# A change to a kernel

A Trainium2 kernel in raw Bass. Each change is traced through the code before it is run; then its result is given, and at the end why.

## The inputs

From the reference program:

~~~python
D_MODEL = 1024
BATCH = 1
SEQ = 512
DEPTH = 1
N_META = 16
GRID_W = 64
NA_WIN_ROWS = 8
NA_WIN_COLS = 16
NA_HEADS = 8
NA_HEAD_DIM = 64
NA_WIDTH = NA_HEADS * NA_HEAD_DIM
GLA_HEADS = 4
GLA_DK = 64
GLA_DV = 128
GLA_KW = GLA_HEADS * GLA_DK
GLA_VW = GLA_HEADS * GLA_DV
GLA_GATE_RANK = 16
GLA_GATE_TAU = 16.0
GLA_CHUNK = 64
MIX_WIDTH = NA_WIDTH + GLA_VW
IN_COLS = 3 * NA_WIDTH + 2 * GLA_KW + 2 * GLA_VW + 2 * GLA_GATE_RANK
D_FF = 2816
CONV_W = 3
RMS_EPS = 1e-6
HEAD_DIM = 64
ATTN_Q_HEADS = D_MODEL // (2 * HEAD_DIM)
ATTN_KV_HEADS = ATTN_Q_HEADS // 4
ATTN_GROUP = ATTN_Q_HEADS // ATTN_KV_HEADS
ATTN_WIDTH = ATTN_Q_HEADS * HEAD_DIM
KV_WIDTH = ATTN_KV_HEADS * HEAD_DIM
WINDOW = 128
BLOCK = 128
ROPE_THETA = 500000.0
ROT_DIM = HEAD_DIM // 4
RWKV_HEADS = D_MODEL // (2 * HEAD_DIM)
RWKV_WIDTH = RWKV_HEADS * HEAD_DIM
DECAY_RANK = 64
ICLR_RANK = 64
GATE_RANK = 128
N_BRANCH = 2
D_FF_2 = 4 * D_MODEL
PLE_DIM = 256
NORM_EPS = 1e-6
GN_EPS = 64e-5
O_Q = 0
def setup_inputs(seed=0):
    out = dict(first_inputs(seed))
    for name, value in second_inputs(seed + 1).items():
        if name != "x":
            out[name + "_2"] = value
    return out
def setup_inputs(seed=0):
    import zlib
    import numpy as np
    out = dict(_drawn_inputs(seed))
    spreads = {}
    factors = {'ffn_conv_b': 3.225,
     'norm_mix_2': 3.439,
     'q_norm_2': 8.0,
     'k_norm_2': 8.0,
     'sink_2': 8.0,
     'w2_2': 6.412,
     'k_k_2': 38.4,
     'k_a_2': 4.629,
     'lnx_w_2': 43.816,
     'lnx_b_2': 64.0,
     'norm_ple_2': 200.0,
     'norm_ffn_2': 8.0,
     'p_2': 6.623,
     'w_ple_gate_2': 8.0,
     'w_ple_2': 6.61}
    for name, (base, spread) in spreads.items():
        noise = np.random.default_rng([zlib.crc32(name.encode()), seed]).standard_normal(out[name].shape)
        drawn = base * np.exp(spread * noise) if base else spread * noise
        out[name] = __import__('jax').numpy.asarray(drawn.astype(out[name].dtype))
    for name, factor in factors.items():
        out[name] = (out[name] * factor).astype(out[name].dtype)
    return out
~~~

## The kernel

This version passes the check below. Parts that the changes do not touch are left out, as marked.

~~~python
import numpy as np
import concourse.bass as bass
from concourse import mybir
from contextlib import ExitStack
F32 = mybir.dt.float32
F32R = mybir.dt.float32r
U8 = mybir.dt.uint8
ALU = mybir.AluOpType
ACT = mybir.ActivationFunctionType
X = mybir.AxisListType.X
P = 128
D = 1024
KT = D // P
META = 16
GRID = 512
L = META + GRID
HALF = L // 2
NEAR = GRID + 2
SLOT = 256
EPS = 1e-6
# ... lines 21 to 26 left out
CH = 64
GATE_RANK = 16
DFF = 2816
FT = DFF // P
D_FF2 = 4096
HD = 64
NB = GRID // P
# ... lines 34 to 41 left out
for _name, _n in (("mix_pre", 8), ("na_gain", 4), ("gla_gain", 1), ("mix_post", 8), ("ffn_pre", 8),
                  ("ffn_post", 8), ("conv_b", 44), ("conv_w0", 44), ("conv_w1", 44), ("conv_w2", 44),
                  ("mix2", 8), ("mu", 14), ("w0", 8), ("a0", 8), ("k_k", 4), ("k_a", 4), ("r_k", 8),
                  ("lnx_w", 4), ("lnx_b", 4), ("ffn2", 8), ("ple", 8)):
# ... lines 46 to 50 left out
for _name, _n in (("ident", P), ("ones", P), ("head_ones", P), ("le", P), ("gt", P), ("ge", P), ("lt", P),
# ... lines 52 to 63 left out
def shape_constants():
# ... lines 65 to 74 left out
    put("ones", 1.0)
# ... lines 76 to 82 left out
    for at, first, count in ((1, 0, 3), (0, 0, 2), (3, 2, 2)):
# ... lines 84 to 107 left out
        self.n0, self.c0, self.count, self.tiles, self.before = n0, c0, count, tiles, before
# ... lines 109 to 117 left out
class Ring:
    def __init__(self, ctx, nc, tag):
        def sem(name):
            return nc.alloc_semaphore(f"{tag}_{name}")
        def sb(name, dt):
            return ctx.enter_context(nc.sbuf_tensor(f"{tag}_{name}", [P, 2, KT * SLOT], dt))
        self.raw, self.hi, self.lo = sb("w_raw", F32), sb("w_hi", F32R), sb("w_lo", F32R)
# ... lines 125 to 127 left out
        self.tile_done = sem("tile_done")
        self.tile_free = sem("tile_free")
        self.phases = []
    def phase(self, count, tiles=2):
        before = self.phases[-1] if self.phases else None
# ... lines 133 to 137 left out
def each_slot(eng, ph, body):
    def peeled(j):
        body(j, (ph.n0 + j) // 2, (ph.n0 + j) % 2)
    head = 2 + ph.n0 % 2
    pairs = (ph.count - head - 1) // 2
    if pairs < 2:
        for j in range(ph.count):
            peeled(j)
        return
    for j in range(head):
        peeled(j)
    with eng.Fori(0, pairs) as i:
        for r in range(2):
            body(head + 2 * i + r, (ph.n0 + head) // 2 + i, r)
    for j in range(head + 2 * pairs, ph.count):
        peeled(j)
def load_phase(sp, R, ph, src, size=KT * SLOT):
# ... lines 155 to 158 left out
    each_slot(sp, ph, load)
def hi_slot(act, nc, R, q, r, free, size=KT * SLOT):
    act.wait_ge(R.loaded[r], 16 * q + 16)
    if free is not None:
        act.wait_ge(R.tile_done, free)
    nc.scalar.activation(R.hi[:, r, 0:size], R.raw[:, r, 0:size], ACT.Copy).then_inc(R.hi_done, 1)
# ... lines 165 to 168 left out
def lo_slot(dve, nc, R, q, r, size=KT * SLOT):
    dve.wait_ge(R.hi_done, 2 * q + r + 1)
    nc.vector.tensor_tensor(R.lo[:, r, 0:size], R.raw[:, r, 0:size], R.hi[:, r, 0:size].bitcast(F32),
                            ALU.subtract).then_inc(R.split, 1)
def lo_next(dve, nc, R, ph, j, q, r):
    if isinstance(j, int) and j == ph.count - 1 and not ph.more:
        return
    lo_slot(dve, nc, R, q + r, 1 - r)
def three_pass(nc, out, w_hi, w_lo, u_hi, u_lo, start, stop):
    nc.tensor.matmul(out, w_hi, u_hi, start=start, stop=False)
    nc.tensor.matmul(out, w_lo, u_hi, start=False, stop=False)
    return nc.tensor.matmul(out, w_hi, u_lo, start=False, stop=stop)
def slots_in(R):
    return R.phases[-1].n0 + R.phases[-1].count
def hi_ahead(act, nc, R, ph, j, q, r):
    if isinstance(j, int) and ph.n0 + j + 2 >= slots_in(R):
        return
    hi_slot(act, nc, R, q + 1, r, ph.done(j))
def lo_ahead(dve, nc, R, ph, j, q, r):
# ... lines 188 to 194 stand in the diff
        t = ph.tiles * j + m
        if past(j, (len(outs) + ph.tiles - 1) // ph.tiles) or (isinstance(t, int) and t >= len(outs)):
            pe.wait_ge(R.tile_free, ph.c0 + t - len(outs) + 1)
        elif m == 0 and isinstance(j, int) and j == 0 and ph.c0:
            pe.wait_ge(R.tile_free, ph.c0)
        for part, (out, tok) in enumerate(outs[place]):
            for k, row in enumerate(rows):
                if ready and part == 0 and isinstance(t, int) and t == 0:
                    pe.wait_ge(ready[0], ready[1] + k + 1)
                at = k * cols + m * P
# ... lines 205 to 210 stand in the diff
            act.wait_ge(loaded[k // 2], 16)
        if k >= 2:
            act.wait_ge(free, k - 1)
        nc.scalar.activation(sq[:, k % 2, 0:tokens], x[:, k, :], ACT.Square).then_inc(squared, 1)
def norm_sum(pe, nc, ones, sq, squared, summed, outs):
    for k in range(KT):
        pe.wait_ge(squared, k + 1)
        for out, tok in outs:
            last = nc.tensor.matmul(out, ones, sq[:, k % 2, tok], start=k == 0, stop=k == KT - 1)
        last.then_inc(summed, 1)
def add_squares(pool, nc, sq, total, squared, added, n=0, count=KT - 1):
# ... lines 222 to 228 stand in the diff
def sum_tokens(pe, nc, C, out, sq, n, groups, start, stop):
    for j in range(groups):
        last = nc.tensor.matmul(out[0:n, j:j + 1], sq[:, n * j:n * j + n], C("ones")[:, 0:1], start=start and j == 0, stop=stop and j == groups - 1)
    return last
def spread_tokens(pe, nc, C, outs, diag, n, groups):
    for j in range(groups):
        out = outs[j * len(outs) // groups]
        c0 = n * (j % (groups // len(outs)))
        last = nc.tensor.matmul(out[:, c0:c0 + n], C("ones")[0:n, :], diag[0:n, j, :], start=True, stop=True)
    return last
def on_diagonal(dve, nc, C, diag, values, n, groups):
    return nc.vector.tensor_tensor(diag[0:n], C("ident")[0:n, 0:n].unsqueeze(1).broadcast_to([n, groups, n]),
                                   values.unsqueeze(2).broadcast_to([n, groups, n]), ALU.mult)
def ahead_hi(act, nc, R, n, free):
    if n < slots_in(R):
        hi_slot(act, nc, R, n // 2, n % 2, free)
# ... lines 245 to 247 left out
def mixer_block(nc, io, C, PV, h, block, R, phases, u_hi, u_lo, acc):
    with ExitStack() as ctx:
        def sem(name):
            return nc.alloc_semaphore(f"m_{name}")
        def sb(name, shape, dt=F32):
            return ctx.enter_context(nc.sbuf_tensor(f"m_{name}", shape, dt))
        def gain(name, k=0):
            at = PARAMS[name][0] + k
            return PV[:, at:at + 1]
# ... lines 257 to 262 left out
        tmp = sb("tmp", [P, 2, 512])
# ... lines 264 to 270 left out
        bank = ctx.enter_context(nc.psum_tensor("m_bank", [P, 8, 512], F32))
# ... lines 272 to 277 left out
        sq = flat[:, 0:2 * L].rearrange("p (a b) -> p a b", a=2)
        unit, rs = flat[:, 2 * L:3 * L], flat[:, 3 * L:4 * L]
# ... lines 280 to 285 left out
        diag = state_flat[:, 0:5 * P].rearrange("p (a b) -> p a b", a=5)
        s = at_flat[:, 0:2 * ROW].rearrange("p (a b) -> p a b", a=2)
        pt = tmp[:].rearrange("p a b -> p (a b)")[:, 0:6 * P].rearrange("p (a b) -> p a b", a=2)
# ... lines 289 to 296 left out
        sq_sum = vg[:, 4, 0:L]
# ... lines 298 to 300 left out
        rows = lambda half, n: slice(64 * half, 64 * half + min(n, CH))
# ... lines 302 to 307 left out
        cut = META + GRID // 2
# ... lines 309 to 312 left out
        squared, summed, std_done, rs_done = sem("squared"), sem("summed"), sem("std_done"), sem("rs_done")
        normed, u_hi_done, u_done, const_loaded = sem("normed"), sem("u_hi_done"), sem("u_done"), sem("const_loaded")
# ... lines 315 to 325 left out
        s_done, s_read, mx_done, p_done, r_done = (sem(x) for x in ("s_done", "s_read", "mx_done", "p_done", "r_done"))
# ... lines 327 to 332 left out
        p_squared, sq_added = sem("p_squared"), sem("sq_added")
# ... lines 334 to 339 left out
        points += [(("scan", 0), 70)] + [(("states", t), 10) for t in range(5)] + [(("norm", 0), 50)]
# ... lines 341 to 343 left out
        for name, count in points:
# ... lines 345 to 356 left out
        def sum_heads(dve, t):
            n = size[t]
            dve.wait_ge(osq, t + 1)
            nc.vector.tensor_reduce(ssq[0:n, t, :], tmp[0:n, t % 2, :].rearrange("p (a b) -> p a b", a=4), X, ALU.add).then_inc(osq_sum, 1)
# ... lines 361 to 406 left out
        def _(pool):
# ... lines 408 to 419 left out
            add_squares(pool, nc, psq, sq_sum, p_squared, sq_added)
        @block.tensor
        def _(pe):
# ... lines 423 to 427 left out
            for k in range(KT):
                pe.wait_ge(u_done, k + 1)
                for r, c0, n, b in first_tiles:
# ... lines 431 to 434 left out
                    if k == KT - 1:
                        last.then_inc(R.tile_done, 1)
            pe.wait_ge(R.split, fm_gla.n0 + 2)
            for m in range(2):
# ... lines 439 to 445 left out
                last.then_inc(R.tile_done, 1)
            def token_tile(out, r, t):
                n, tk = size[t], tok[t]
                for k in range(KT):
# ... lines 450 to 455 left out
                    if k == KT - 1:
                        last.then_inc(R.tile_done, 1)
# ... lines 458 to 477 left out
            def products():
                for g in range(TILES):
                    n, m = slot_at(g)
                    r = n % 2
                    if m == 0:
                        pe.wait_ge(R.split, n + 1)
                    if g < FM:
                        pe.wait_ge(R.tile_free, fm_na.c0 + g)
                        for k in range(KT):
                            w = slice(k * SLOT + m * P, k * SLOT + m * P + P)
                            for left, right in ((R.hi, u_hi), (R.lo, u_hi), (R.hi, u_lo)):
                                start, stop = k == 0 and left is R.hi and right is u_hi, k == KT - 1 and right is u_lo
                                nc.tensor.matmul(bank[:, 6, 0:cut], left[:, r, w], right[:, k, 0:cut], start=start, stop=stop)
                                yield
                                last = nc.tensor.matmul(bank[:, 7, 0:GRID // 2], left[:, r, w], right[:, k, cut:L], start=start, stop=stop)
                                if stop:
                                    last.then_inc(R.tile_done, 1)
                                yield
                    else:
                        pe.wait_ge(R.tile_free, fm_na.c0 + (g if g == FM else g - 1))
                        yield from token_tile(bank[0:size[m], 6 + g % 2, 0:SLOT], r, m)
# ... lines 499 to 592 left out
            def half_products():
                for g in range(KT):
# ... lines 595 to 603 left out
                    for k in range(4):
                        c0 = 1024 * (m // 2) + k * SLOT + (m % 2) * P
                        for left, right in ((R.hi, u_hi), (R.lo, u_hi), (R.hi, u_lo)):
                            start, stop = k == 0 and left is R.hi and right is u_hi, k == 3 and right is u_lo
                            for i in range(2):
                                last = nc.tensor.matmul(bank[:, 6 + i, 0:HALF], left[:, r, c0:c0 + P], right[:, 4 + k, halves[i]],
                                                        start=start, stop=stop)
                                if stop and i == 1:
                                    last.then_inc(R.tile_done, 1)
# ... lines 613 to 634 left out
            def turn(i):
                count = near(i // NA_H)[1]
                pe.wait_ge(p_done, i + 1)
# ... lines 638 to 647 left out
            def values(i):
# ... lines 649 to 655 left out
                cols = slice(P * (hh // 2), P * (hh // 2) + P)
# ... lines 657 to 711 left out
        def _(act):
# ... lines 713 to 719 left out
            nc.scalar.activation(unit.rearrange("p (a b) -> p a b", a=2), bank[:, 4:6, 0:HALF], ACT.Sqrt,
                                 scale=1.0 / D, bias=EPS).then_inc(std_done, 1)
# ... lines 722 to 772 left out
            for t in range(5):
# ... lines 774 to 780 left out
                nc.scalar.activation(e_end[0:n, :, :].rearrange("p a b -> p (a b)"), bank[0:n, 3, :], ACT.Exp,
                                     scale=1.0 / 16).then_inc(e_done, 1)
# ... lines 783 to 814 left out
            def read_o(i):
# ... lines 816 to 820 left out
                nc.scalar.activation(gbuf(t)[:, hh // 2, c0:c0 + 64], bank[:, b, P + c0:P + c0 + 64], ACT.Copy,
                                     scale=rden[:, i:i + 1]).then_inc(o_read, 1)
# ... lines 823 to 874 left out
            for t in range(5):
                act.wait_ge(ot_done, t + 1)
                for f in range(4):
                    nc.scalar.activation(mixed_of(u_hi, f, t), turned_of(t, f), ACT.Copy,
                                         scale=gain("na_gain", f)).then_inc(mix_hi, 1)
# ... lines 880 to 888 left out
        def _(dve):
# ... lines 890 to 941 left out
            for t in range(5):
# ... lines 943 to 947 left out
                for d in range(2):
# ... lines 949 to 954 left out
                    cols = slice(min(n, CH) - 1, n, CH) if d == 0 else slice(0, n, CH)
# ... lines 956 to 1096 left out
def ffn_block(nc, io, C, PV, h, rms, block, R, into, out, groups, u_hi, u_lo, acc, before):
    with ExitStack() as ctx:
        def sem(name):
            return nc.alloc_semaphore(f"f_{name}")
        def sb(name, shape, dt=F32):
            return ctx.enter_context(nc.sbuf_tensor(f"f_{name}", shape, dt))
# ... lines 1103 to 1105 left out
        y_hi, y_lo = sb("y_hi", [P, 9, GRID], F32R), sb("y_lo", [P, 9, GRID], F32R)
        h_sq = sb("h_sq", [P, 2, L])
        T, TG = L // 6, 6
        diag = sb("diag", [P, TG, T])
        stat = sb("stat", [P, 2, TG])
# ... lines 1111 to 1113 left out
        bank = ctx.enter_context(nc.psum_tensor("f_bank", [P, 8, 512], F32))
        sq = c[:, 0, :, 0:GRID]
        sum_x = acc[:, :, 0:GRID]
        sq_sum = a[:, 0, 0, 0:GRID]
        sq_added = sem("sq_added")
        part = NEAR // 2
        halves = [slice(L - NEAR - 1, L - part), slice(L - part - 1, L)]
        outs = [[(bank[:, 2 * t + i, 0:part + 1], halves[i]) for i in range(2)] for t in range(4)]
# ... lines 1122 to 1126 left out
        u_hi_done, u_done, h_squared, h_summed = (sem(x) for x in ("u_hi_done", "u_done", "h_squared", "h_summed"))
        tok_sum, tok_std, tok_rs, tok_diag, row_done, row_read, centre = (
            sem(x) for x in ("tok_sum", "tok_std", "tok_rs", "tok_diag", "row_done", "row_read", "centre"))
        edges, convd, gelu_done, y_made, y_hi_done, y_done, acc_done = (
            sem(x) for x in ("edges", "convd", "gelu_done", "y_made", "y_hi_done", "y_done", "acc_done"))
        psquared, scaled, added = (sem(x) for x in ("psquared", "scaled", "added"))
# ... lines 1133 to 1185 left out
        def _(act):
# ... lines 1187 to 1200 left out
            def hidden(ph, t0, j, q, r):
                t = t0 + j
                for m in range(2):
# ... lines 1204 to 1206 left out
                    nc.scalar.activation(c[:, r, m, :], a[:, r, m, 0:NEAR], ACT.Identity,
                                         scale=column("conv_w1", FT * m + t), bias=column("conv_b", FT * m + t)).then_inc(centre, 1)
# ... lines 1209 to 1297 left out
def attention_block(nc, io, C, PV, h, zr, attn_t, stage, gate_pre, rms, block, R, qkv, mixed, gates, u_hi, u_lo, acc, before):
    with ExitStack() as ctx:
        def sem(name):
            return nc.alloc_semaphore(f"a_{name}")
        def sb(name, shape, dt=F32):
            return ctx.enter_context(nc.sbuf_tensor(f"a_{name}", shape, dt))
        def gain(name, k=0):
            at = PARAMS[name][0] + k
            return PV[:, at:at + 1]
        x = h[:, :, META:L]
        u_hi, u_lo = u_hi[:, :, 0:GRID], u_lo[:, :, 0:GRID]
        tmp = acc[:, :, 0:GRID]
# ... lines 1310 to 1322 left out
        bank = ctx.enter_context(nc.psum_tensor("a_bank", [P, 8, 512], F32))
        row_rs = rms[:, META:L]
        flat = lambda a: a.rearrange("p a b -> p (a b)")
        diag = flat(s[:])[:, 0:GRID].rearrange("p (a b) -> p a b", a=NB)
# ... lines 1327 to 1332 left out
        scaled, added, u_hi_done, u_done, x_squared, x_summed = (
            sem(x_) for x_ in ("scaled", "added", "u_hi_done", "u_done", "x_squared", "x_summed"))
        tok_sum, tok_std, tok_rs, tok_diag, row_done, row_read = (
            sem(x_) for x_ in ("tok_sum", "tok_std", "tok_rs", "tok_diag", "row_done", "row_read"))
# ... lines 1337 to 1340 left out
        s_done, s_read, s_sink, mx_done, p_done, r_done, t_done, pt_copied, o_done, o_read, ta, ta_read = (
# ... lines 1342 to 1381 left out
        def _(pe):
# ... lines 1383 to 1416 left out
            def products():
                for g in range(TILES):
                    m, r = g % 2, side_of(g)
                    if m == 0:
                        pe.wait_ge(R.split, mixed.n0 + g // 2 + 1)
                    pe.wait_ge(R.tile_free, mixed.c0 + max(g - 1, 0))
                    for k in range(KT):
                        at = k * SLOT + m * P
                        w_hi, w_lo = R.hi[:, r, at:at + P], R.lo[:, r, at:at + P]
                        nc.tensor.matmul(tile_bank(g), w_hi, u_hi[:, k, :], start=k == 0, stop=False)
                        yield
                        nc.tensor.matmul(tile_bank(g), w_lo, u_hi[:, k, :], start=False, stop=False)
                        yield
                        last = nc.tensor.matmul(tile_bank(g), w_hi, u_lo[:, k, :], start=False, stop=k == KT - 1)
                        if k == KT - 1:
                            last.then_inc(R.tile_done, 1)
                        yield
# ... lines 1434 to 1503 left out
        def _(act):
# ... lines 1505 to 1514 left out
            def qkv_slot(j, q, r):
                if j == 0:
                    act.wait_ge(tok_rs, 2)
                for t in range(NB):
                    act.wait_ge(R.tile_done, qkv.c0 + NB * j + t + 1)
                    nc.scalar.activation(tok[:, t, SLOT * j:SLOT * j + SLOT], bank[:, 4 + t, 0:SLOT], ACT.Copy,
                                         scale=pre[:, t:t + 1]).then_inc(R.tile_free, 1)
# ... lines 1522 to 1553 left out
            def read_o(i):
# ... lines 1555 to 1558 left out
                nc.scalar.activation(tok[:, n, hh * HD:hh * HD + HD], bank[:, 2 + i % 2, at:at + HD], ACT.Copy,
                                     scale=rden[:, i:i + 1]).then_inc(o_read, 1)
# ... lines 1561 to 1692 left out
def rwkv_block(nc, io, C, PV, zr, rw_t):
    with ExitStack() as ctx:
        def sem(name):
            return nc.alloc_semaphore(f"r_{name}")
        def sb(name, shape, dt=F32):
            return ctx.enter_context(nc.sbuf_tensor(f"r_{name}", shape, dt))
# ... lines 1699 to 1710 left out
        sg, rate, cum, before = (sb(n, [P, GRID]) for n in ("sg", "rate", "cum", "before"))
# ... lines 1712 to 1726 left out
        stat = reset[:, 0:16 * NB].rearrange("p (a b c) -> p a b c", a=2, b=NB)
        bank = ctx.enter_context(nc.psum_tensor("r_bank", [P, 8, 512], F32))
# ... lines 1729 to 1733 left out
        side_done, side_read, summed, c_done, e_done, kd1, kd_done, tt_done, bonus_done = (
            sem(n) for n in ("side_done", "side_read", "summed", "c_done", "e_done", "kd1", "kd_done", "tt_done", "bonus_done"))
        a_done, a_read, x_init, z_done, z_read, p_done, x_done, pt_done, xt_done = (
# ... lines 1737 to 1778 left out
        def _(pe):
# ... lines 1780 to 1812 left out
            def attention(u):
# ... lines 1814 to 1817 left out
                def products(left, right, b, at, hh, half, out):
                    for t in range(NB):
                        for h, f, o in zip(hh, half, out):
                            tk = slice(P * t + CH * f, P * t + CH * f + CH)
                            last = nc.tensor.matmul(bank[o, b + h, at + t * CH:at + t * CH + CH], left[hp(h), d, tk],
                                                    right[hp(h), d, tk], start=True, stop=True)
                    return last
# ... lines 1825 to 1845 left out
            def level_products(u, k):
                if k == 1:
                    pe.wait_ge(a_read, 6 * u + 3)
                else:
                    pe.wait_ge(x_done, (NX - 1) * u + k - 1)
                block_products(lambda hh, half, t: bank[swap(hh, half), 4 + hh, t * CH:t * CH + CH],
                               lambda hh, half, t: ab_t[hp(half), hh, t, :], lambda hh, half, t: x[hp(half), hh, t, :]).then_inc(z_done, 1)
            def update(u, k):
# ... lines 1854 to 1858 left out
                if k < NX:
                    block_products(lambda hh, half, t: bank[hp(half), 2 + hh, t * CH:t * CH + CH],
                                   lambda hh, half, t: x_t[swap(hh, half), hh, t, :],
                                   lambda hh, half, t: z[swap(hh, half), hh, t, :]).then_inc(p_done, 1)
# ... lines 1863 to 1983 left out
        def _(act):
            def rates(u):
# ... lines 1986 to 1990 left out
                nc.scalar.activation(sg[:], bank[:, 6 + n % 2, :], ACT.Tanh, scale=0.5, bias=half_w0[:, 4 * d + fi:4 * d + fi + 1]).then_inc(side_read, 1)
                act.wait_ge(side_done, n + 2)
                nc.scalar.activation(rate[:], bank[:, 7 - n % 2, :], ACT.Tanh, scale=0.5, bias=half_a0[:, 4 * d + fi:4 * d + fi + 1]).then_inc(side_read, 1)
                act.wait_ge(side_read, n + 1)
                nc.scalar.activation(sg[:], sg[:], ACT.Identity, scale=0.5, bias=0.5).then_inc(sg_done, 1)
            def decays(u):
                act.wait_ge(c_done, u + 1)
                nc.scalar.activation(e_neg[:], cum[:], ACT.Exp, scale=KAPPA).then_inc(e_done, 1)
                nc.scalar.activation(e_pos[:], cum[:], ACT.Exp, scale=-KAPPA).then_inc(e_done, 1)
                nc.scalar.activation(before[:], before[:], ACT.Exp, scale=-KAPPA).then_inc(e_done, 1)
# ... lines 2001 to 2031 left out
            for fi in range(RW_FI):
                if fi >= 2:
                    act.wait_ge(ksum, fi - 1)
                nc.scalar.activation(bz[:, fi % 2, :], zr[:, K_ + fi, :], ACT.Square, scale=column("k_k", fi)).then_inc(sqk, 1)
            for fi in range(RW_FI):
                act.wait_ge(ksum, fi + 1)
                nc.scalar.activation(rw_t[:, fi, :], bank[:, fi, :], ACT.Sqrt).then_inc(kstd, 1)
# ... lines 2039 to 2041 left out
            nc.scalar.activation(zr[:, 13, :], zr[:, 13, :], ACT.Tanh, scale=0.5).then_inc(gate_tanh, 1)
            act.wait_ge(gate_tanh, 1)
            nc.scalar.activation(zr[:, 13, :], zr[:, 13, :], ACT.Identity, scale=0.5, bias=0.5).then_inc(gate_sig, 1)
# ... lines 2045 to 2068 left out
            for t in range(NB):
# ... lines 2070 to 2072 left out
                nc.scalar.activation(tiles(bz[:, t % 2, :]), zr[:, V_:V_ + RW_FI, t * P:t * P + P], ACT.Square).then_inc(ysq, 1)
            act.wait_ge(var, NB)
            nc.scalar.activation(stat[:, 1], stat[:, 1], ACT.Sqrt, scale=1.0 / HD, bias=GN_EPS).then_inc(gstd, 1)
            for fi in range(RW_FI):
# ... lines 2077 to 2079 left out
                nc.scalar.activation(bz[:, fi % 2, :], bank[:, 6 + fi % 2, :], ACT.Identity, scale=column("lnx_w", fi),
                                     bias=column("lnx_b", fi)).then_inc(scaled, 1)
        @block.vector
        def _(dve):
            def sums(u):
                fi, d = unit(u)
                dve.wait_ge(sg_done, u + 1)
                if u:
                    dve.wait_ge(e_done, 3 * u)
                nc.vector.tensor_tensor_scan(cum[:], reset[:], sg[:], 0.0, ALU.mult, ALU.add).then_inc(summed, 1)
            def decay_sums(u):
                fi, d = unit(u)
                dve.wait_ge(summed, 3 * fi + d + 1)
                if d == 0:
                    nc.vector.tensor_tensor(before[:], cum[:], sg[:], ALU.subtract).then_inc(c_done, 1)
                else:
                    total = chunked(cum[:])[:, :, CH - 1:CH].broadcast_to([P, NCH, CH])
                    nc.vector.tensor_tensor(chunked(before[:]), total, chunked(cum[:]), ALU.subtract).then_inc(summed, 1)
                    dve.wait_ge(summed, 3 * fi + 3)
# ... lines 2099 to 2122 left out
            def scale(u):
# ... lines 2124 to 2187 left out
            def inverse_lengths(fi):
                dve.wait_ge(kmax, fi + 1)
                nc.vector.reciprocal(rw_t[:, fi, :], rw_t[:, fi, :]).then_inc(krec, 1)
# ... lines 2191 to 2204 left out
            sums(0)
# ... lines 2206 to 2209 left out
            scale(0)
            scale_bonus(0)
            scale_reads(0)
            for u in range(NU):
                attention(u)
                more = u + 1 < NU
                for k in range(1, LEVELS):
                    if k < NX:
                        dve.wait_ge(p_done, (NX - 1) * u + k)
                        nc.vector.copy_predicated(changed_in(x, k, u % 2), level(u % 2, k), changed_out(2, k, u % 2)).then_inc(x_done, 1)
# ... lines 2220 to 2231 left out
                    if more and k == 1:
                        sums(u + 1)
# ... lines 2234 to 2238 left out
                    elif more and k == 4:
                        scale(u + 1)
# ... lines 2241 to 2257 left out
            per_head = lambda k, t: stat[:, k, t, :].rearrange("p (a b) -> p a b", a=4)
            over_head = lambda k, t: per_head(k, t).unsqueeze(3).broadcast_to([P, 4, 2, HD])
            dve.wait_ge(y0_read, NU)
            for t in range(NB):
# ... lines 2262 to 2268 left out
                nc.vector.tensor_scalar(stat[:, 0, t, :], stat[:, 0, t, :], 1.0 / HD, None, ALU.mult).then_inc(mean, 1)
                dve.wait_ge(mean, 2 * t + 2)
                nc.vector.tensor_tensor(y(t), y(t), over_head(0, t), ALU.subtract).then_inc(centred, 1)
# ... lines 2272 to 2274 left out
            nc.vector.reciprocal(stat[:, 1], stat[:, 1]).then_inc(grs, 1)
# ... lines 2276 to 2284 left out
def merge_block(nc, io, C, PV, h, attn_t, rw_t, gate_pre):
    with ExitStack() as ctx:
        def sem(name):
            return nc.alloc_semaphore(f"g_{name}")
        def sb(name, shape, dt=F32):
            return ctx.enter_context(nc.sbuf_tensor(f"g_{name}", shape, dt))
        def gain(name, k=0):
            at = PARAMS[name][0] + k
            return PV[:, at:at + 1]
        R = Ring(ctx, nc, "g")
        GROUPS = D_FF2 // D
        up = R.phase(4, 4)
        out = R.phase(4)
        ff1, ff2 = [], []
        for _ in range(GROUPS):
            ff1.append(R.phase(4))
            ff2.append(R.phase(4))
        ple = R.phase(1, 8)
        pgate = R.phase(4)
        x = h[:, :, META:L]
        u_hi, u_lo = sb("u_hi", [P, KT, GRID], F32R), sb("u_lo", [P, KT, GRID], F32R)
# ... lines 2306 to 2327 stand in the diff
        @block.sync
        def _(sp):
            def load_up(j, q, r):
                if j >= 2:
                    sp.wait_ge(R.split, j - 1)
                sp.dma_start(R.raw[:, r, :], io["w_up"][j, :, :]).then_inc(R.loaded[r], 16)
                if j == 1:
                    for k in range(4):
                        sp.dma_start(branch[:, 4 * k:4 * k + 4, :], gate_pre[:, 4 * k:4 * k + 4, :]).then_inc(gate_loaded[k], 16)
            each_slot(sp, up, load_up)
            sp.dma_start(p_raw[:], io["p"]).then_inc(p_loaded, 16)
            load_phase(sp, R, out, io["w_out"])
            for g in range(GROUPS):
                load_phase(sp, R, ff1[g], io["w_ff1"][4 * g:4 * g + 4])
                load_phase(sp, R, ff2[g], io["w_ff2"][4 * g:4 * g + 4])
            load_phase(sp, R, ple, io["w_ple"])
            load_phase(sp, R, pgate, io["w_ple_gate"])
            for t in range(KT):
                sp.wait_ge(x_done, t + 1)
                sp.dma_start(io["out"][:, t, :], x[:, t, :]).then_inc(stored, 16)
            sp.wait_ge(stored, 16 * KT)
        @block.gpsimd
# ... lines 2350 to 2383 stand in the diff
                    if j >= 1:
                        tile(2 * j - 2)
                        tile(2 * j - 1)
                each_slot(act, ph, slot)
# ... lines 2388 to 2399 stand in the diff
                nc.scalar.activation(y_hi[:, 4 * b:4 * b + 4, :], branches[b][:], ACT.Copy).then_inc(split_hi, 1)
            hi_slot(act, nc, R, 0, 0, None)
            def up_slot(j, q, r):
                hi_next(act, nc, R, up, j, q, r)
                act.wait_ge(gate_loaded[j], 16)
                for t in range(4 * j, 4 * j + 4):
                    nc.scalar.activation(branch[:, t, :], branch[:, t, :], ACT.Sigmoid).then_inc(gate_open, 1)
                if j >= 2:
                    for t in range(4 * (j - 2), 4 * (j - 2) + 4):
# ... lines 2409 to 2468 stand in the diff
                                        ALU.subtract).then_inc(split_lo, 1)
            lo_slot(dve, nc, R, 0, 0)
            def up_slot(j, q, r):
                lo_next(dve, nc, R, up, j, q, r)
                for m in range(4):
                    t = 4 * j + m
                    dve.wait_ge(R.tile_done, up.c0 + t + 1)
                    dve.wait_ge(gate_open, t + 1)
                    nc.vector.tensor_tensor(branch[:, t, :], bank[:, m, :], branch[:, t, :], ALU.mult).then_inc(R.tile_free, 1)
                if j >= 2:
                    for t in range(4 * (j - 2), 4 * (j - 2) + 4):
                        dve.wait_ge(R.tile_free, up.c0 + KT + t + 1)
                        nc.vector.tensor_tensor(branch[:, t, :], branch[:, t, :], branch[:, KT + t, :], ALU.add).then_inc(both, 1)
                    for t in range(4 * (j - 2), 4 * (j - 2) + 4):
# ... lines 2483 to 2507 stand in the diff
                    dve.wait_ge(R.tile_done, ple.c0 + t + 1)
# ... lines 2509 to 2519 stand in the diff
            each_slot(dve, pgate, pgate_slot)
class Consts:
    def __init__(self, t):
        self.all = t
    def __call__(self, name):
        at, n = CONSTS[name]
        return self.all[:, at:at + n]
def two_layers(nc, io):
    with ExitStack() as ctx:
        C = Consts(ctx.enter_context(nc.sbuf_tensor("consts", [P, N_CONSTS], F32)))
        PV = ctx.enter_context(nc.sbuf_tensor("params", [P, N_PARAMS], F32))
        h = ctx.enter_context(nc.sbuf_tensor("h", [P, KT, L], F32))
        rms = ctx.enter_context(nc.sbuf_tensor("rms", [P, L], F32))
        gate_pre = nc.dram_tensor("gate_pre", (P, 2 * KT, GRID), F32).ap()
        late = ExitStack()
        before = nc.snapshot_sems()
        with ExitStack() as shared:
# ... lines 2537 to 2544 left out
            u_hi, u_lo = (shared.enter_context(nc.sbuf_tensor(n, [P, KT, L], F32R)) for n in ("u_hi", "u_lo"))
            acc = shared.enter_context(nc.sbuf_tensor("acc", [P, KT, L], F32))
            block = shared.enter_context(nc.Block())
            after_mixer = mixer_block(nc, io, C, PV, h, block, R, mixer, u_hi, u_lo, acc)
            after_ffn = ffn_block(nc, io, C, PV, h, rms, block, R, into, out, groups, u_hi, u_lo, acc, after_mixer)
            attn_t, rw_t = (ctx.enter_context(nc.sbuf_tensor(n, [P, 4, GRID], F32, side="right")) for n in ("attn_t", "rw_t"))
            zr = late.enter_context(nc.sbuf_tensor("zr", [P, 14, GRID], F32, side="right"))
            attention_block(nc, io, C, PV, h, zr, attn_t, rw_t, gate_pre, rms, block, R, qkv, mixed, gates, u_hi, u_lo, acc, after_ffn)
# ... lines 2553 to 2560 left out
def _slots(w, rows=KT, cols=SLOT):
    r, n = w.shape
    assert r == rows * P and n % cols == 0
    return np.ascontiguousarray(w.reshape(rows, P, n // cols, cols).transpose(2, 1, 0, 3).reshape(n // cols, P, rows * cols))
def _columns(*vectors):
    return np.concatenate([np.asarray(v).reshape(-1, P).T for v in vectors], axis=1)
def pack(inputs):
# ... lines 2568 to 2572 left out
    z = np.pad(w[:, 3072:3104], ((0, 0), (0, SLOT - 32)))
# ... lines 2574 to 2576 left out
    pairs = np.concatenate([wf[:, :DFF].reshape(D, FT, 1, P), wf[:, DFF:].reshape(D, FT, 1, P)], axis=2)
    a["w_ffn_in"] = _slots(pairs.reshape(D, 2 * DFF))
    wo = i["w_ffn_out"][0]
    a["w_ffn_out"] = np.concatenate([_slots(np.pad(wo[g * D:(g + 1) * D], ((0, max(0, (g + 1) * D - DFF)), (0, 0)))) for g in range(3)])
# ... lines 2581 to 2595 left out
    q = w2[:, 0:512].reshape(D, 2, 4, HD).transpose(0, 2, 1, 3).reshape(D, 512)
# ... lines 2597 to 2605 left out
    a["w_ff2"] = np.concatenate([_slots(i["w_ff2_2"][0][g * D:(g + 1) * D]) for g in range(4)])
# ... lines 2607 to 2611 left out
def kernel(**inputs):
# ... lines 2613 to 2624 left out
    return np.ascontiguousarray(out.transpose(2, 1, 0).reshape(1, GRID, D))
~~~

## The check

Each version is built for the chip and then run in the instruction-level simulator with its race detector on. The run must end, and the outputs must be finite and agree with the reference within bounds. A version can fail by a data race, a semaphore race, a deadlock, NaN or inf, wrong values, a read of memory that it has not written, or a refusal by the build. The simulator fills memory that was never written with NaN and refuses most reads of bytes that still belong to an earlier tile.

## Change 1, to the kernel above

~~~diff
--- before.py
+++ after.py
@@ -188,7 +188,7 @@
     if isinstance(j, int) and ph.n0 + j + 2 >= slots_in(R):
         return
     lo_slot(dve, nc, R, q + 1, r)
-def gemm_slot(pe, nc, R, ph, j, q, r, u_hi, u_lo, outs, rows=range(KT), cols=SLOT, ready=None):
+def gemm_slot(pe, nc, R, ph, j, q, r, u_hi, u_lo, outs, rows=range(KT), cols=SLOT, ready=None, then=None):
     pe.wait_ge(R.split, 2 * q + r + 1)
     for m in range(ph.tiles):
         place = (r * ph.tiles + m) % len(outs)
@@ -205,6 +205,8 @@
                 last = three_pass(nc, out, R.hi[:, r, at:at + P], R.lo[:, r, at:at + P],
                                   u_hi[:, row, tok], u_lo[:, row, tok], k == 0, k == len(rows) - 1)
         last.then_inc(R.tile_done, 1)
+        if then:
+            then(m)
 def norm_square(act, nc, x, sq, free, squared, tokens, loaded):
     for k in range(KT):
         if k % 2 == 0:
@@ -222,7 +224,7 @@
     for k in range(count):
         pool.wait_ge(squared, KT * n + k + 1)
         if k:
-            pool.wait_ge(added, KT * n + k)
+            pool.wait_ge(added, count * n + k)
             nc.gpsimd.tensor_tensor(total, total, sq[:, k % 2, :], ALU.add).then_inc(added, 1)
         else:
             nc.gpsimd.tensor_copy(total, sq[:, k % 2, :]).then_inc(added, 1)
@@ -2306,22 +2308,24 @@
         y_hi, y_lo = sb("y_hi", [P, KT, GRID], F32R), sb("y_lo", [P, KT, GRID], F32R)
         branch = sb("branch", [P, 2 * KT, GRID])
         p_raw = sb("p_raw", [P, 2, GRID])
-        sq, std, rs = branch[:, 8:10, :], branch[:, 10, :], branch[:, 11, :]
-        sq_sum_t = sb("sq_sum", [P, GRID])
-        sq_sum = sq_sum_t[:]
-        tmp = branch[:, 12:16, :]
+        p_hi, p_lo = sb("p_hi", [P, 2, GRID], F32R), sb("p_lo", [P, 2, GRID], F32R)
+        sq = branch[:, 8:10, :]
+        rows = sb("rows", [P, 3, GRID])
+        sq_sum, rs, diag = rows[:, 0, :], rows[:, 1, :], rows[:, 2, :].rearrange("p (a b) -> p a b", a=NB)
+        stat_t = sb("stat", [P, NB])
+        stat = stat_t[:]
         bank = ctx.enter_context(nc.psum_tensor("g_bank", [P, 8, 512], F32))
         whole = slice(0, GRID)
         outs = [[(bank[:, b, :], whole)] for b in range(4)]
         NORMS = {1: "ffn2", 2: "ple"}
         sq_added = sem("sq_added")
-        squared, summed, std_done, rs_done, normed, u_hi_done, u_done = (
-            sem(n) for n in ("squared", "summed", "std_done", "rs_done", "normed", "u_hi_done", "u_done"))
+        squared, tok_sum, tok_std, tok_rs, tok_diag, row_done, row_read, u_hi_done, u_done = (
+            sem(n) for n in ("squared", "tok_sum", "tok_std", "tok_rs", "tok_diag", "row_done", "row_read", "u_hi_done", "u_done"))
         split_hi, split_lo, gate_open, both, m_hi, m_done = (
             sem(n) for n in ("split_hi", "split_lo", "gate_open", "both", "m_hi", "m_done"))
         gate_loaded = [sem(f"gate_loaded{k}") for k in range(4)]
-        relu_hi, relu_sq, relu_done, p_loaded, p_hi, p_done, ple_read, ple_gated, x_done, stored = (
-            sem(n) for n in ("relu_hi", "relu_sq", "relu_done", "p_loaded", "p_hi", "p_done", "ple_read", "ple_gated", "x_done", "stored"))
+        relu_hi, relu_sq, relu_done, p_loaded, p_hi_done, p_done, gated, ple_gated, x_done, stored = (
+            sem(n) for n in ("relu_hi", "relu_sq", "relu_done", "p_loaded", "p_hi_done", "p_done", "gated", "ple_gated", "x_done", "stored"))
         branches = (attn_t, rw_t)
         flat = lambda a, t: a[:, bass.ds(t, 1), :].rearrange("p o n -> p (o n)")
         block = ctx.enter_context(nc.Block())
@@ -2350,34 +2354,48 @@
         def _(pool):
             for n in range(2):
                 if n:
-                    pool.wait_ge(summed, n)
-                add_squares(pool, nc, sq, sq_sum, squared, sq_added, n, KT)
+                    pool.wait_ge(tok_sum, n)
+                add_squares(pool, nc, sq, sq_sum, squared, sq_added, n)
         @block.tensor
         def _(pe):
-            def norm(n):
-                pe.wait_ge(sq_added, KT * n)
-                nc.tensor.matmul(bank[:, 4, :], C("ones"), sq_sum, start=True, stop=True).then_inc(summed, 1)
-            def products(ph, hi, lo, rows=range(KT), cols=SLOT, ready=None):
-                each_slot(pe, ph, lambda j, q, r: gemm_slot(pe, nc, R, ph, j, q, r, hi, lo, outs, rows, cols, ready))
+            def sums(n):
+                pe.wait_ge(sq_added, (KT - 1) * n)
+                sum_tokens(pe, nc, C, bank[:, 4, :], sq_sum, P, NB, True, False)
+                pe.wait_ge(squared, KT * n)
+                sum_tokens(pe, nc, C, bank[:, 4, :], sq[:, (KT - 1) % 2, :], P, NB, False, True).then_inc(tok_sum, 1)
+            def spread(n):
+                pe.wait_ge(tok_diag, n)
+                spread_tokens(pe, nc, C, [bank[:, 5, :]], diag, P, NB).then_inc(row_done, 1)
+            def products(ph, hi, lo, rows=range(KT), cols=SLOT, ready=None, then=None):
+                each_slot(pe, ph, lambda j, q, r: gemm_slot(pe, nc, R, ph, j, q, r, hi, lo, outs, rows, cols, ready,
+                                                            then and (lambda m: then(j, m))))
+            def after_first(j, m):
+                if j == 0:
+                    (sums, spread)[m](1)
+            def after_ple(j, m):
+                if m == 3:
+                    sums(2)
+            def after_gate(j, m):
+                if j == 0 and m == 0:
+                    spread(2)
             pe.wait_ge(split_lo, 2)
             each_slot(pe, up, lambda j, q, r: gemm_slot(pe, nc, R, up, j, q, r, y_hi, y_lo, outs,
                                                        range(4 * (j // 2), 4 * (j // 2) + 4), 512))
             products(out, u_hi, u_lo, ready=(m_done, 0))
-            norm(1)
             for g in range(GROUPS):
-                products(ff1[g], u_hi, u_lo, ready=(u_done, 0) if g == 0 else None)
-                products(ff2[g], y_hi, y_lo, ready=(relu_done, KT * g))
+                products(ff1[g], y_hi, y_lo, ready=(u_done, 0) if g == 0 else None, then=after_first if g == 0 else None)
+                products(ff2[g], u_hi, u_lo, ready=(relu_done, KT * g))
             pe.wait_ge(p_done, 1)
-            products(ple, y_hi, y_lo, range(2), D)
-            norm(2)
-            products(pgate, u_hi, u_lo, ready=(u_done, KT))
+            products(ple, p_hi, p_lo, range(2), D, then=after_ple)
+            products(pgate, y_hi, y_lo, ready=(u_done, KT), then=after_gate)
         @block.scalar
         def _(act):
             def squares(n, ph):
                 def tile(t):
                     act.wait_ge(R.tile_free, ph.c0 + t + 1)
+                    nc.scalar.activation(y_hi[:, t, :], x[:, t, :], ACT.Copy, scale=gain(NORMS[n], t)).then_inc(u_hi_done, 1)
                     if t >= 2:
-                        act.wait_ge(sq_added, KT * (n - 1) + t - 1)
+                        act.wait_ge(sq_added, (KT - 1) * (n - 1) + t - 1)
                     nc.scalar.activation(sq[:, t % 2, :], x[:, t, :], ACT.Square).then_inc(squared, 1)
                 def slot(j, q, r):
                     hi_next(act, nc, R, ph, j, q, r)
@@ -2388,12 +2406,10 @@
                 tile(KT - 2)
                 tile(KT - 1)
             def norm(n):
-                act.wait_ge(summed, n)
-                nc.scalar.activation(std, bank[:, 4, :], ACT.Sqrt, scale=1.0 / D, bias=EPS).then_inc(std_done, 1)
-            def norm_hi(n):
-                for k in range(KT):
-                    act.wait_ge(normed, KT * (n - 1) + k + 1)
-                    nc.scalar.activation(u_hi[:, k, :], tmp[:, k % 4, :], ACT.Copy).then_inc(u_hi_done, 1)
+                act.wait_ge(tok_sum, n)
+                nc.scalar.activation(stat, bank[:, 4, 0:NB], ACT.Sqrt, scale=1.0 / D, bias=EPS).then_inc(tok_std, 1)
+                act.wait_ge(row_done, n)
+                nc.scalar.activation(rs, bank[:, 5, :], ACT.Copy).then_inc(row_read, 1)
             def weights(ph):
                 each_slot(act, ph, lambda j, q, r: hi_next(act, nc, R, ph, j, q, r))
             for b in range(2):
@@ -2409,60 +2425,54 @@
                         act.wait_ge(both, t + 1)
                         nc.scalar.activation(u_hi[:, t, :], branch[:, t, :], ACT.Copy).then_inc(m_hi, 1)
             each_slot(act, up, up_slot)
+            act.wait_ge(p_loaded, 16)
+            nc.scalar.activation(p_hi[:], p_raw[:], ACT.Copy).then_inc(p_hi_done, 1)
             squares(1, out)
-            norm(1)
-            norm_hi(1)
             for g in range(GROUPS):
                 def relu_slot(j, q, r, g=g):
                     hi_next(act, nc, R, ff1[g], j, q, r)
+                    if g == 0 and j == 0:
+                        norm(1)
                     for m in range(2):
                         t = 2 * j + m
-                        act.wait_ge(R.tile_done, ff1[g].c0 + t + 1)
-                        if KT * g + t >= 4:
-                            act.wait_ge(relu_done, KT * g + t - 3)
-                        nc.scalar.activation(branch[:, 4 + t % 4, :], bank[:, (2 * r + m) % 4, :], ACT.Relu).then_inc(R.tile_free, 1)
                         act.wait_ge(R.tile_free, ff1[g].c0 + t + 1)
-                        nc.scalar.activation(y_hi[:, t, :], branch[:, 4 + t % 4, :], ACT.Square).then_inc(relu_hi, 1)
+                        nc.scalar.activation(u_hi[:, t, :], branch[:, 4 + t % 4, :], ACT.Square).then_inc(relu_hi, 1)
                 each_slot(act, ff1[g], relu_slot)
                 if g < GROUPS - 1:
                     weights(ff2[g])
             squares(2, ff2[-1])
-            act.wait_ge(p_loaded, 16)
-            nc.scalar.activation(y_hi[:, 0:2, :], p_raw[:], ACT.Copy).then_inc(p_hi, 1)
             weights(ple)
             norm(2)
-            norm_hi(2)
             def pgate_slot(j, q, r):
                 hi_next(act, nc, R, pgate, j, q, r)
                 for m in range(2):
                     t = 2 * j + m
-                    act.wait_ge(R.tile_done, pgate.c0 + t + 1)
-                    nc.scalar.activation(branch[:, 8 + t, :], bank[:, (2 * r + m) % 4, :], ACT.Sigmoid).then_inc(R.tile_free, 1)
-            act.wait_ge(u_done, 2 * KT)
+                    act.wait_ge(R.tile_free, pgate.c0 + t + 1)
+                    nc.scalar.activation(branch[:, 8 + t, :], branch[:, 8 + t, :], ACT.Sigmoid).then_inc(gated, 1)
             each_slot(act, pgate, pgate_slot)
         @block.vector
         def _(dve):
             def norm(n):
-                dve.wait_ge(std_done, n)
-                nc.vector.reciprocal(rs, std).then_inc(rs_done, 1)
-                dve.wait_ge(rs_done, n)
-                for k in range(KT + 1):
-                    if k < KT:
-                        if k >= 4:
-                            dve.wait_ge(u_done, KT * (n - 1) + k - 3)
-                        nc.vector.scalar_tensor_tensor(tmp[:, k % 4, :], x[:, k, :], gain(NORMS[n], k), rs, ALU.mult, ALU.mult).then_inc(normed, 1)
-                    if k:
-                        dve.wait_ge(u_hi_done, KT * (n - 1) + k)
-                        nc.vector.tensor_tensor(u_lo[:, k - 1, :], tmp[:, (k - 1) % 4, :], u_hi[:, k - 1, :].bitcast(F32),
-                                                ALU.subtract).then_inc(u_done, 1)
-            def add_to_x(ph):
+                dve.wait_ge(tok_std, n)
+                nc.vector.reciprocal(stat, stat).then_inc(tok_rs, 1)
+                dve.wait_ge(tok_rs, n)
+                on_diagonal(dve, nc, C, diag, stat, P, NB).then_inc(tok_diag, 1)
+            def add_to_x(ph, n=None):
+                def low(t):
+                    dve.wait_ge(u_hi_done, KT * (n - 1) + t + 1)
+                    nc.vector.scalar_tensor_tensor(y_lo[:, t, :], x[:, t, :], gain(NORMS[n], t), y_hi[:, t, :].bitcast(F32),
+                                                   ALU.mult, ALU.subtract).then_inc(u_done, 1)
                 def slot(j, q, r):
                     lo_next(dve, nc, R, ph, j, q, r)
                     for m in range(2):
                         t = 2 * j + m
                         dve.wait_ge(R.tile_done, ph.c0 + t + 1)
                         nc.vector.tensor_tensor(x[:, t, :], bank[:, (2 * r + m) % 4, :], x[:, t, :], ALU.add).then_inc(R.tile_free, 1)
+                        if n and t:
+                            low(t - 1)
                 each_slot(dve, ph, slot)
+                if n:
+                    low(KT - 1)
             for b in range(2):
                 dve.wait_ge(split_hi, b + 1)
                 nc.vector.tensor_tensor(y_lo[:, 4 * b:4 * b + 4, :], branches[b][:], y_hi[:, 4 * b:4 * b + 4, :].bitcast(F32),
@@ -2483,25 +2493,31 @@
                         dve.wait_ge(m_hi, t + 1)
                         nc.vector.tensor_tensor(u_lo[:, t, :], branch[:, t, :], u_hi[:, t, :].bitcast(F32), ALU.subtract).then_inc(m_done, 1)
             each_slot(dve, up, up_slot)
-            add_to_x(out)
-            norm(1)
+            dve.wait_ge(p_hi_done, 1)
+            nc.vector.tensor_tensor(p_lo[:], p_raw[:], p_hi[:].bitcast(F32), ALU.subtract).then_inc(p_done, 1)
+            add_to_x(out, 1)
             for g in range(GROUPS):
                 def relu_slot(j, q, r, g=g):
                     lo_next(dve, nc, R, ff1[g], j, q, r)
+                    if g == 0 and j == 0:
+                        norm(1)
+                        dve.wait_ge(row_read, 1)
                     for m in range(2):
                         t = 2 * j + m
                         a = branch[:, 4 + t % 4, :]
+                        dve.wait_ge(R.tile_done, ff1[g].c0 + t + 1)
+                        if KT * g + t >= 4:
+                            dve.wait_ge(relu_hi, KT * g + t - 3)
+                        nc.vector.scalar_tensor_tensor(a, bank[:, (2 * r + m) % 4, :], 0.0, rs, ALU.max, ALU.mult).then_inc(R.tile_free, 1)
                         dve.wait_ge(R.tile_free, ff1[g].c0 + t + 1)
                         nc.vector.tensor_tensor(branch[:, 12 + t % 4, :], a, a, ALU.mult).then_inc(relu_sq, 1)
                         dve.wait_ge(relu_sq, KT * g + t + 1)
                         dve.wait_ge(relu_hi, KT * g + t + 1)
-                        nc.vector.tensor_tensor(y_lo[:, t, :], branch[:, 12 + t % 4, :], y_hi[:, t, :].bitcast(F32),
+                        nc.vector.tensor_tensor(u_lo[:, t, :], branch[:, 12 + t % 4, :], u_hi[:, t, :].bitcast(F32),
                                                 ALU.subtract).then_inc(relu_done, 1)
                 each_slot(dve, ff1[g], relu_slot)
                 dve.wait_ge(R.tile_free, ff1[g].end())
-                add_to_x(ff2[g])
-            dve.wait_ge(p_hi, 1)
-            nc.vector.tensor_tensor(y_lo[:, 0:2, :], p_raw[:], y_hi[:, 0:2, :].bitcast(F32), ALU.subtract).then_inc(p_done, 1)
+                add_to_x(ff2[g], 2 if g == GROUPS - 1 else None)
             def ple_slot(j, q, r):
                 lo_next(dve, nc, R, ple, j, q, r)
                 for t in range(KT):
@@ -2509,11 +2525,14 @@
                     nc.vector.tensor_copy(branch[:, t, :], bank[:, (8 * r + t) % 4, :]).then_inc(R.tile_free, 1)
             each_slot(dve, ple, ple_slot)
             norm(2)
+            dve.wait_ge(row_read, 2)
             def pgate_slot(j, q, r):
                 lo_next(dve, nc, R, pgate, j, q, r)
                 for m in range(2):
                     t = 2 * j + m
-                    dve.wait_ge(R.tile_free, pgate.c0 + t + 1)
+                    dve.wait_ge(R.tile_done, pgate.c0 + t + 1)
+                    nc.vector.tensor_tensor(branch[:, 8 + t, :], bank[:, (2 * r + m) % 4, :], rs, ALU.mult).then_inc(R.tile_free, 1)
+                    dve.wait_ge(gated, t + 1)
                     nc.vector.tensor_tensor(branch[:, t, :], branch[:, t, :], branch[:, 8 + t, :], ALU.mult).then_inc(ple_gated, 1)
                     dve.wait_ge(ple_gated, t + 1)
                     nc.vector.tensor_tensor(x[:, t, :], branch[:, t, :], x[:, t, :], ALU.add).then_inc(x_done, 1)
~~~

### Trace

1. The hunks, in the diff's order.
- `gemm_slot` gains `then`, called after each tile's `tile_done` increment.
- `add_squares` waits on `count * n + k` instead of `KT * n + k`.
- Allocations: `p_hi`, `p_lo` (4 KiB each), `rows` (6 KiB, replacing the 2 KiB `sq_sum`), `stat` (16 bytes). `std` and `tmp` leave `branch`. The semaphores change names.
- Pool: two rounds of seven adds, with round 2 waiting on `tok_sum`.
- PE: `sums` into bank 4, `spread` into bank 5; ff1 and pgate read `y_*`, ff2 reads `u_*`, ple reads `p_*`.
- ACT: `y_hi = x*gain` inside `squares`; `norm` reads banks 4 and 5; relu and pgate no longer read PSUM.
- DVE: `low` writes `y_lo`; relu and pgate read the bank and multiply by `rs`.

2. Slot numbering. The phases have n0 = 0 (up), 4 (out), 8, 12, ... 36 (ff2[3]), 40 (ple), 41 (pgate). For count 4, `head` is 2 or 3 and `pairs` is 0, so `each_slot` peels every trip. `j` is therefore a Python integer, and `if j == 0` and `(sums, spread)[m](1)` resolve at build time.

3. `add_squares`, n=0: k=0..6 gives `sq_added` 7. n=1: k=1 waits for 8, which is the increment of its own k=0. `squared` still runs at 8 per round, and pool waits `KT * n + k + 1`. ACT at t=7 of round 1 waits `sq_added` 6, so add k=5 has released `sq[:,1]`. Round 2, t=2 waits 8, so add k=0 of that round is done. Other callers with n=0 see no change. The one printed caller in the mixer passes no n.

4. `sums(1)`: it waits `sq_added` 7, then `squared` 8, and reads `sq[:, 1]`, which holds tile 7. Of the first four one-column matmuls only j=0 has start. The Trainium skill's PSUM page says that start clears the bits of the whole bank, so columns 1 to 3 overwrite; the second group of four then adds onto set bits. Only column 3 of the second group stops. The sum of eight tiles is complete, and `tok_sum` follows the last matmul. Does ACT overwrite `sq[:,1]` in round 2 too early? ACT passed `act.wait_ge(tok_sum, n)` in `norm(1)` first.

5. Out phase: can `low` and `squares` wait on each other? In DVE slot j, m=1, `low(2j)` needs `u_hi_done` 2j+1, which ACT gives in its slot j+1 after `hi_next(j+1)`. The body of `hi_next` is left out; from `hi_slot` it needs a loaded raw slot and the `tile_done` of the slot whose buffer it takes. For slot j+2 that means raw loaded after slot j was split, and PE finished with slot j. DVE has already passed `tile_done` for tile 2j+1 and added it before `low(2j)`, so neither depends on the blocked `low`. ACT's `tile(2j)` then needs `tile_free` for tile 2j, which is given, and `sq_added`, which pool gives from `squared`; the `y_hi` copy precedes that wait anyway. At the end `low(6)` and `low(7)` meet ACT's tail `tile(6)`, `tile(7)`. There is no cycle.

6. Who still reads `y_hi` and `y_lo` when these are rewritten? PE in up. ACT writes after `tile_free` of out tile t, which follows PE's out tile, hence all of up. In round 2, ff2[3]'s tiles follow ff1[3], the last reader of the earlier `y`. The relu writes of `u_hi`, `u_lo` follow `tile_done` of ff1[g], which PE issues after ff2[g-1] (after out for g=0).

7. ff1[0] slot 0. PE tile 0 waits `tile_free` at `ff1.c0`, then `u_done` 1..8, all given by out's `low`. `sums(1)` follows. Tile 1 has no `tile_free` wait (t=1, m=1). `spread(1)` waits `tok_diag` 1. ACT: `hi_next`, `norm(1)`: `tok_sum` 1, Sqrt to `stat`, then `row_done` 1. DVE: `lo_next`, `tok_std` 1, reciprocal, `tok_rs`, diagonal, then `row_read` 1. DVE holds off draining tiles here, but PE needs no drained tile before t=4, at slot 2. The chain sums, std, rs, diag, spread, read closes.

8. `spread_tokens` with one output: `c0` is 0, 128, 256, 384 in bank 5. Each matmul starts anew, clearing bits but not data, and nothing is accumulated later. `diag` is 4*128 = 512 floats of `rows`. `rs` is then the row value on every partition, read from bank 5 after `row_done`. Bank 4 in round 2: PE's second `sums` follows `spread(1)`, which depended on `tok_std` 1, the read of bank 4. Bank 5 in round 2 follows `row_read` 1 through DVE and `tok_diag` 2.

9. Relu at g=0, t=0: DVE takes max(bank,0)*rs, equal to relu(bank*rs) since rs is positive. The operands are one PSUM and one SBUF tensor; the PSUM page allows a single PSUM tensor input. At t=4, `a` is `branch[:, 4]`; `relu_hi` 1 shows that ACT has read it, and `relu_sq` 1 was waited by DVE at t=0. ACT's Square waits `tile_free`, incremented by the write of `a`. `tile_free` now has DVE as its only producer in all phases, so its count does not mix engines.

10. `branch[:, 12 + t % 4]` loses the old ACT wait on `relu_done`. Is rewriting it at t=4 safe against DVE's own subtract at t=0? Later DVE instructions, such as the `relu_sq` one of t=1 and the `tile_free` one of t=4, are waited for before the rewrite. The PSUM page calls the VectorE queue strict FIFO, and this is a write behind an older read, several waited instructions back. No stale read results.

11. ple and pgate. `p_hi` is written by ACT after `p_loaded`, `p_lo` by DVE after `p_hi_done`; PE waits `p_done`. The load of p is issued after up, with no wait of its own. After ple tile 3, `sums(2)` waits `sq_added` 14 and `squared` 16, both from ff2[3]'s tiles. DVE drains all eight ple tiles, then `norm(2)`. PE's pgate tile 0 waits `tile_free` at `pgate.c0`, given before `norm(2)`, and `u_done` 9..16; then `spread(2)`. ACT's `weights(ple)` prepares pgate slot 0 before `norm(2)`, so tile 0 can run. The chain closes.

12. `branch[:, 8+t]` in pgate overlaps `sq` for t=0,1. DVE writes after `row_read` 2, which goes back through `tok_sum` 2 to the last reads by pool and PE. ACT's in-place Sigmoid waits `tile_free`, and DVE's product waits `gated`. `x` is updated only after that, beyond the squares and `low` reads.

13. Arithmetic: ff1 on x*gain, multiplied by rs per token, is the old normalised product; the gate does the same before Sigmoid. `y_lo = x*gain - y_hi` keeps the three-pass precision.

14. Space: Ring 48, u and y 64, branch 32, p 12, rows 6 gives 162 KiB, plus `stat`, h, rms, params and the two branch tensors, about 197.7 KiB. The constants' widths are partly left out, so the total cannot be formed; some 10 KiB remain up to the SBUF page's usable 208 KiB for columns of which seven 128-wide blocks (3.5 KiB) are printed. Some doubt remains.

15. Nothing found fails. The riskiest new access is PE's second `sums` read of `sq[:, 1]` with its later reuse; `pe.wait_ge(squared, KT * n)` and ACT's `act.wait_ge(tok_sum, n)` close it. The forecast is a pass, with space the remaining doubt.

Verdict before the run: it passes the check (chance of passing: 84 in 100).

### Result

The version passed the check. It also gave the right result on a Trainium2 chip.

## Why change 1 passed

A near version deadlocked:

~~~text
DeadlockException: Deadlock detected!
simulate(): machine quiescent with 19 timeline(s) still parked — deadlock:
  core 0 I-16447: parked on SemWait { wait: SyncWait { sync_type: semaphore, id: 103, ant_name: Some("g_w_split"), wait_mode: sem_ge_imm, wait_value: Some(41), wait_reg: None }, receive_overhead_ns: 0 }
  core 0 I-16496: parked on SemWait { wait: SyncWait { sync_type: semaphore, id: 106, ant_name: Some("g_sq_added"), wait_mode: sem_ge_imm, wait_value: Some(9), wait_reg: None }, receive_overhead_ns: 35 }
[cut]
~~~

From that version to this one:

~~~diff
--- before.py
+++ after.py
@@ -225,5 +225,5 @@
         pool.wait_ge(squared, KT * n + k + 1)
         if k:
-            pool.wait_ge(added, KT * n + k)
+            pool.wait_ge(added, count * n + k)
             nc.gpsimd.tensor_tensor(total, total, sq[:, k % 2, :], ALU.add).then_inc(added, 1)
         else:
~~~

The easiest place to break is the Pool chain in `add_squares`. The merge block now calls it with the default `count=KT - 1`, so each round gives seven increments of `sq_added`. Round n=0 ends at 7. In round n=1 the copy makes 8, and the add at k=1 waits `count * n + k` = 7 + 1 = 8, which that copy meets.

The near version keeps `KT * n + k`, so the same add waits for 9 while only 8 can ever be reached: its own increment would be the ninth. The message shows a wait on `g_sq_added` for 9.

ACT's `tile(2)` in `squares(2, ff2[-1])` needs 7 + 2 - 1 = 8 and passes, but `tile(3)` needs 9, so ACT likely parks there too, in slot 2 of `ff2[-1]`, before the `hi_next` of slot 3 that by trace step 5 would make the high half of slot 40. DVE then cannot split slot 40, and PE at the ple phase waits `R.split` for 41. A wait for 41 on `g_w_split` is the other one printed.

The message names no engines: the wait for 9 fits Pool's add at k=1 and ACT's `tile(3)` alike, and 41 fits PE at slot 40, though a load that waits for the same split could show it too. The rule comes from the code: a chained wait must use the number of increments per round. `squared` keeps `KT * n`, because ACT squares eight tiles per round.

The trace in hindsight. The forecast was right. Step 3 decided it: "k=1 waits for 8, which is the increment of its own k=0", with `squared` kept at 8 per round; the near version's wait for 9 fits the count of seven per round on `sq_added`, and the pass bears out both counts. Step 5 rested on the left-out bodies of `hi_next` and `load_phase`, step 7 on the unprinted `past`, and step 14 could not form the space total. The result settles all three: the build found room and the run ended. Step 15 names the `sq[:, 1]` reuse as riskiest, although the near version broke at the count closed in step 3.

To carry over. When a helper that chains waits on its own semaphore over several rounds is called with fewer steps per round, recompute each wait's per-round factor from that semaphore's own increments, and keep it apart from semaphores that still count the old number.
